# Final RMS norm rewritten: sum of squares on the tensor engine, early gain multiply on the vector engine, output stored in quarters

A Trainium2 kernel in raw Bass, reviewed for correctness before it was run.

## The reference

~~~python
import math
import jax, jax.numpy as jnp
from jax import lax
import numpy as np
D_MODEL = 1024
BATCH = 1
SEQ = 256
DEPTH = 2
N_MEM = 256
HEAD_DIM = 64
MIX_WIDTH = D_MODEL
MEM_HEADS = 4
MEM_WIDTH = MEM_HEADS * HEAD_DIM
MAIN_WIDTH = MIX_WIDTH - MEM_WIDTH
SB_HEADS = MAIN_WIDTH // HEAD_DIM
CONV_WIDTH = 3
D_FF = -(-8 * D_MODEL // (3 * 256)) * 256
N_A_LAYERS = DEPTH // 2
N_B_LAYERS = DEPTH - N_A_LAYERS
BLOCK_Q = 128
EPS = 1e-6
def rmsnorm(x, g):
    xf = x.astype(jnp.float32)
    y = xf * lax.rsqrt(jnp.mean(xf * xf, axis=-1, keepdims=True) + EPS)
    return (y * g.astype(jnp.float32)).astype(x.dtype)
def causal_short_conv(u, w):
    c = u.shape[-1]
    return lax.conv_general_dilated(
        u, w[:, None, :].astype(u.dtype), window_strides=(1,),
        padding=[(CONV_WIDTH - 1, 0)],
        dimension_numbers=("NWC", "WIO", "NWC"),
        feature_group_count=c)
def memory_cross_attention(q, mem_k, mem_v):
    scale = 1.0 / math.sqrt(HEAD_DIM)
    s = jnp.einsum("bshd,bmhd->bhsm", q.astype(jnp.float32), mem_k.astype(jnp.float32)) * scale
    p = jax.nn.softmax(s, axis=-1)
    o = jnp.einsum("bhsm,bmhd->bshd", p, mem_v.astype(jnp.float32))
    return o.astype(q.dtype)
def stick_breaking_attention(q, k, v):
    b, s_len, h, d = q.shape
    scale = 1.0 / math.sqrt(d)
    qh = jnp.transpose(q, (0, 2, 1, 3)).astype(jnp.float32)
    kh = jnp.transpose(k, (0, 2, 1, 3)).astype(jnp.float32)
    vh = jnp.transpose(v, (0, 2, 1, 3)).astype(jnp.float32)
    outs = []
    for blk in range(s_len // BLOCK_Q):
        start = blk * BLOCK_Q
        end = start + BLOCK_Q
        qb = qh[:, :, start:end]
        kb = kh[:, :, :end]
        vb = vh[:, :, :end]
        z = jnp.einsum("bhtd,bhsd->bhts", qb, kb) * scale
        t_idx = start + jnp.arange(BLOCK_Q)[:, None]
        s_idx = jnp.arange(end)[None, :]
        causal = s_idx < t_idx
        log_not = jnp.where(causal, jax.nn.log_sigmoid(-z), 0.0)
        tail = lax.cumsum(log_not, axis=3, reverse=True) - log_not
        log_a = jax.nn.log_sigmoid(z) + tail
        a = jnp.where(causal, jnp.exp(log_a), 0.0)
        outs.append(jnp.einsum("bhts,bhsd->bhtd", a, vb))
    o = jnp.concatenate(outs, axis=2)
    return jnp.transpose(o, (0, 2, 1, 3)).astype(q.dtype)
def swiglu(h, w_gate, w_up, w_down):
    return (jax.nn.silu(h @ w_gate) * (h @ w_up)) @ w_down
def first_inputs(seed: int = 0) -> dict:
    key = jax.random.key(seed)
    ks = jax.random.split(key, 16)
    f32 = jnp.float32
    def nrm(k, shape, fan_in):
        return jax.random.normal(k, shape, f32) * (fan_in ** -0.5)
    def gain(k, shape):
        return jnp.ones(shape, f32) + 0.02 * jax.random.normal(k, shape, f32)
    x = jax.random.normal(ks[0], (BATCH, SEQ, D_MODEL), f32)
    mem = jax.random.normal(ks[1], (BATCH, N_MEM, D_MODEL), f32)
    return {
        "x": x,
        "mem": mem,
        "mix_norm": gain(ks[2], (DEPTH, D_MODEL)),
        "a_in": nrm(ks[3], (N_A_LAYERS, D_MODEL, 3 * MAIN_WIDTH + MEM_WIDTH), D_MODEL),
        "conv_w": nrm(ks[4], (N_A_LAYERS, CONV_WIDTH, MAIN_WIDTH), CONV_WIDTH),
        "b_in": nrm(ks[5], (N_B_LAYERS, D_MODEL, MAIN_WIDTH + MEM_WIDTH), D_MODEL),
        "kv_norm": gain(ks[6], (D_MODEL,)),
        "w_kv_shared": nrm(ks[7], (D_MODEL, 2 * MAIN_WIDTH), D_MODEL),
        "w_mem_kv": nrm(ks[8], (DEPTH, D_MODEL, 2 * MEM_WIDTH), D_MODEL),
        "w_o": nrm(ks[9], (DEPTH, MIX_WIDTH, D_MODEL), MIX_WIDTH),
        "ffn_norm": gain(ks[10], (DEPTH, D_MODEL)),
        "w_gate": nrm(ks[11], (DEPTH, D_MODEL, D_FF), D_MODEL),
        "w_up": nrm(ks[12], (DEPTH, D_MODEL, D_FF), D_MODEL),
        "w_down": nrm(ks[13], (DEPTH, D_FF, D_MODEL), D_FF),
        "mem_norm": gain(ks[14], (D_MODEL,)),
        "final_norm": gain(ks[15], (D_MODEL,)),
    }
def first_block(x, mem, mix_norm, a_in, conv_w, b_in, kv_norm, w_kv_shared, w_mem_kv,
              w_o, ffn_norm, w_gate, w_up, w_down, mem_norm, final_norm):
    b, s_len, _ = x.shape
    m_len = mem.shape[1]
    mem_n = rmsnorm(mem, mem_norm)
    k_sh = None
    v_sh = None
    for i in range(DEPTH):
        h = rmsnorm(x, mix_norm[i])
        mkv = (mem_n @ w_mem_kv[i]).reshape(b, m_len, 2, MEM_HEADS, HEAD_DIM)
        mem_k, mem_v = mkv[:, :, 0], mkv[:, :, 1]
        if i < N_A_LAYERS:
            p = h @ a_in[i]
            b_gate = p[..., :MAIN_WIDTH]
            c_gate = p[..., MAIN_WIDTH:2 * MAIN_WIDTH]
            u = p[..., 2 * MAIN_WIDTH:3 * MAIN_WIDTH]
            q_mem = p[..., 3 * MAIN_WIDTH:]
            y_main = b_gate * causal_short_conv(c_gate * u, conv_w[i])
        else:
            j = i - N_A_LAYERS
            p = h @ b_in[j]
            q_sb = p[..., :MAIN_WIDTH].reshape(b, s_len, SB_HEADS, HEAD_DIM)
            q_mem = p[..., MAIN_WIDTH:]
            y_main = stick_breaking_attention(q_sb, k_sh, v_sh).reshape(b, s_len, MAIN_WIDTH)
        y_mem = memory_cross_attention(
            q_mem.reshape(b, s_len, MEM_HEADS, HEAD_DIM), mem_k, mem_v
        ).reshape(b, s_len, MEM_WIDTH)
        x = x + jnp.concatenate([y_main, y_mem], axis=-1) @ w_o[i]
        x = x + swiglu(rmsnorm(x, ffn_norm[i]), w_gate[i], w_up[i], w_down[i])
        if i == N_A_LAYERS - 1:
            kv = (rmsnorm(x, kv_norm) @ w_kv_shared).reshape(b, s_len, 2, SB_HEADS, HEAD_DIM)
            k_sh, v_sh = kv[:, :, 0], kv[:, :, 1]
    return rmsnorm(x, final_norm)
DEPTH_2 = 1
GRID_W = 64
CTX_LEN = 256
N_MOD = 6
SGU_WIDTH = 1024
SGU_CHUNK = 128
SGU_GROUPS = 8
SGU_GROUP_DIM = SGU_WIDTH // SGU_GROUPS
GLA_HEADS = 4
GLA_KEY_DIM = D_MODEL // 2
GLA_VAL_DIM = D_MODEL
GLA_HEAD_K = GLA_KEY_DIM // GLA_HEADS
GLA_HEAD_V = GLA_VAL_DIM // GLA_HEADS
GLA_RANK = 16
GLA_GATE_NORMALIZER = 16.0
GLA_CHUNK = 64
D_FF_2 = 2816
CONV_K = 3
IN_SPLITS = (SGU_WIDTH, SGU_WIDTH, GLA_KEY_DIM, GLA_VAL_DIM, D_MODEL, D_MODEL, GLA_KEY_DIM, GLA_VAL_DIM, 2 * GLA_RANK)
D_IN = sum(IN_SPLITS)
OFF_KVG = sum(IN_SPLITS[:6])
def _split(z, sizes):
    offs = [int(o) for o in np.cumsum(sizes)[:-1]]
    return jnp.split(z, offs, axis=-1)
def _rms_norm(x, g):
    xf = x.astype(jnp.float32)
    y = xf * lax.rsqrt(jnp.mean(xf * xf, axis=-1, keepdims=True) + EPS)
    return (y * g.astype(jnp.float32)).astype(x.dtype)
def _layer_norm(x, g, b):
    xf = x.astype(jnp.float32)
    mu = jnp.mean(xf, axis=-1, keepdims=True)
    var = jnp.mean(jnp.square(xf - mu), axis=-1, keepdims=True)
    y = (xf - mu) * lax.rsqrt(var + EPS)
    return (y * g.astype(jnp.float32) + b.astype(jnp.float32)).astype(x.dtype)
def _modulate(h, shift, scale):
    return h * (1 + scale) + shift
def _spatial_gating(u, vs, ln_g, ln_b, w_s, b_s):
    bsz, length, _ = u.shape
    n = length // SGU_CHUNK
    vn = _layer_norm(vs, ln_g, ln_b).reshape(bsz, n, SGU_CHUNK, SGU_GROUPS, SGU_GROUP_DIM)
    s = jnp.einsum('gpq,bnqgc->bnpgc', w_s, vn) + b_s.T[:, :, None]
    return u * s.reshape(bsz, length, SGU_WIDTH)
def _heads(a, hd):
    return a.reshape(a.shape[0], a.shape[1], GLA_HEADS, hd).astype(jnp.float32)
def _log_decay(lr, w2, b2):
    z = (lr @ w2 + b2).astype(jnp.float32)
    la = jax.nn.log_sigmoid(z) / GLA_GATE_NORMALIZER
    return la.reshape(lr.shape[0], lr.shape[1], GLA_HEADS, GLA_HEAD_K)
def _gla_direction(q, k, v, log_a, s0):
    bsz, t, h, _ = k.shape
    n = t // GLA_CHUNK
    def chunks(a):
        return a.reshape(bsz, n, GLA_CHUNK, h, a.shape[-1])
    k, v, log_a = chunks(k), chunks(v), chunks(log_a)
    b = jnp.cumsum(log_a, axis=2)
    b_last = b[:, :, -1:]
    k_dec = k * jnp.exp(b_last - b)
    cm = lambda a: jnp.moveaxis(a, 1, 0)
    xs_state = (cm(k_dec), cm(v), cm(jnp.exp(b_last[:, :, 0])))
    if q is None:
        def step_state(s, xs):
            kd, vv, dec = xs
            return dec[..., None] * s + jnp.einsum('bchk,bchv->bhkv', kd, vv), None
        s_final, _ = lax.scan(step_state, s0, xs_state)
        return None, s_final
    q = chunks(q)
    q_dec = q * jnp.exp(b)
    k_inv = k * jnp.exp(-b)
    mask = jnp.tril(jnp.ones((GLA_CHUNK, GLA_CHUNK), dtype=bool))
    scores = jnp.where(mask, jnp.einsum('bnchk,bnshk->bnhcs', q_dec, k_inv), 0.0)
    o_intra = jnp.einsum('bnhcs,bnshv->bnchv', scores, v)
    def step(s, xs):
        qd, kd, vv, dec = xs
        o = jnp.einsum('bchk,bhkv->bchv', qd, s)
        return dec[..., None] * s + jnp.einsum('bchk,bchv->bhkv', kd, vv), o
    s_final, o_inter = lax.scan(step, s0, (cm(q_dec),) + xs_state)
    o = o_intra + jnp.moveaxis(o_inter, 0, 1)
    return o.reshape(bsz, t, h, -1), s_final
def _gla_bidir(q, k, v, lr, w2, b2, s0f, s0b):
    la_f = _log_decay(lr[..., :GLA_RANK], w2[0], b2[0])
    la_b = _log_decay(lr[..., GLA_RANK:], w2[1], b2[1])
    flip = lambda a: None if a is None else a[:, ::-1]
    o_f, s_f = _gla_direction(q, k, v, la_f, s0f)
    o_b, s_b = _gla_direction(flip(q), flip(k), flip(v), flip(la_b), s0b)
    o = None if q is None else o_f + flip(o_b)
    return o, s_f, s_b
def _token_mixer(h, w_in, sgu_ln_g, sgu_ln_b, sgu_w, sgu_b, gla_w2, gla_b2, gla_norm_g,
                 w_br_a, w_br_b, w_o, s0f, s0b):
    z = h @ w_in
    u, vs, q, r, ga, gb, k, v, lr = _split(z, IN_SPLITS)
    a = _spatial_gating(jax.nn.gelu(u, approximate=False), jax.nn.gelu(vs, approximate=False),
                        sgu_ln_g, sgu_ln_b, sgu_w, sgu_b)
    qh = _heads(q, GLA_HEAD_K) * (GLA_HEAD_K ** -0.5)
    o, s_f, s_b = _gla_bidir(qh, _heads(k, GLA_HEAD_K), _heads(v, GLA_HEAD_V), lr, gla_w2, gla_b2, s0f, s0b)
    o = o * lax.rsqrt(jnp.mean(o * o, axis=-1, keepdims=True) + EPS)
    o = o.reshape(h.shape[0], h.shape[1], GLA_VAL_DIM) * gla_norm_g.astype(jnp.float32)
    ob = o.astype(h.dtype) * jax.nn.silu(r)
    merged = jax.nn.sigmoid(ga) * (a @ w_br_a) + jax.nn.sigmoid(gb) * (ob @ w_br_b)
    return merged @ w_o, s_f, s_b
def _context_states(hc, w_in, gla_w2, gla_b2, s0):
    k, v, lr = _split(hc @ w_in[:, OFF_KVG:], IN_SPLITS[6:])
    _, s_f, s_b = _gla_bidir(None, _heads(k, GLA_HEAD_K), _heads(v, GLA_HEAD_V), lr, gla_w2, gla_b2, s0, s0)
    return s_f, s_b
def _conv_ffn(h, rows, w_up, conv_w, conv_b, w_down):
    bsz, length, _ = h.shape
    a, val = _split(h @ w_up, (D_FF_2, D_FF_2))
    img = a.reshape(bsz, rows, length // rows, D_FF_2)
    a = lax.conv_general_dilated(img, conv_w[:, :, None, :], (1, 1), 'SAME',
                                 dimension_numbers=('NHWC', 'HWIO', 'NHWC'),
                                 feature_group_count=D_FF_2) + conv_b
    return (jax.nn.gelu(a.reshape(bsz, length, D_FF_2), approximate=False) * val) @ w_down
def second_inputs(seed: int = 0) -> dict:
    key = jax.random.key(seed)
    ks = jax.random.split(key, 32)
    def nrm(k, shape, scale):
        return jax.random.normal(k, shape, jnp.float32) * scale
    def gain(k, shape):
        return 1.0 + nrm(k, shape, 0.1)
    D = D_MODEL
    return {
        "x": nrm(ks[0], (BATCH, SEQ, D), 1.0),
        "c": nrm(ks[1], (BATCH, D), 1.0),
        "ctx": nrm(ks[2], (BATCH, CTX_LEN, D), 1.0),
        "c_ctx": nrm(ks[3], (D,), 1.0),
        "w_ada": nrm(ks[4], (DEPTH_2, D, N_MOD * D), 0.5 * D ** -0.5),
        "b_ada": nrm(ks[5], (DEPTH_2, N_MOD * D), 0.01),
        "norm1_g": gain(ks[6], (DEPTH_2, D)),
        "norm2_g": gain(ks[7], (DEPTH_2, D)),
        "w_in": nrm(ks[8], (DEPTH_2, D, D_IN), D ** -0.5),
        "sgu_ln_g": gain(ks[9], (DEPTH_2, SGU_WIDTH)),
        "sgu_ln_b": nrm(ks[10], (DEPTH_2, SGU_WIDTH), 0.01),
        "sgu_w": nrm(ks[11], (DEPTH_2, SGU_GROUPS, SGU_CHUNK, SGU_CHUNK), 0.5 * SGU_CHUNK ** -0.5),
        "sgu_b": gain(ks[12], (DEPTH_2, SGU_GROUPS, SGU_CHUNK)),
        "gla_w2": nrm(ks[13], (DEPTH_2, 2, GLA_RANK, GLA_KEY_DIM), GLA_RANK ** -0.5),
        "gla_b2": nrm(ks[14], (DEPTH_2, 2, GLA_KEY_DIM), 0.1),
        "gla_norm_g": gain(ks[15], (DEPTH_2, GLA_VAL_DIM)),
        "w_br_a": nrm(ks[16], (DEPTH_2, SGU_WIDTH, D), SGU_WIDTH ** -0.5),
        "w_br_b": nrm(ks[17], (DEPTH_2, GLA_VAL_DIM, D), GLA_VAL_DIM ** -0.5),
        "w_o": nrm(ks[18], (DEPTH_2, D, D), D ** -0.5),
        "ffn_w_up": nrm(ks[19], (DEPTH_2, D, 2 * D_FF_2), D ** -0.5),
        "ffn_conv_w": nrm(ks[20], (DEPTH_2, CONV_K, CONV_K, D_FF_2), 1.0 / CONV_K),
        "ffn_conv_b": nrm(ks[21], (DEPTH_2, D_FF_2), 0.01),
        "ffn_w_down": nrm(ks[22], (DEPTH_2, D_FF_2, D), D_FF_2 ** -0.5),
        "final_norm_g": gain(ks[23], (D,)),
    }
def second_block(x, c, ctx, c_ctx, w_ada, b_ada, norm1_g, norm2_g, w_in, sgu_ln_g, sgu_ln_b, sgu_w, sgu_b,
              gla_w2, gla_b2, gla_norm_g, w_br_a, w_br_b, w_o, ffn_w_up, ffn_conv_w, ffn_conv_b,
              ffn_w_down, final_norm_g):
    bsz, seq, _ = x.shape
    rows = seq // GRID_W
    s0 = jnp.zeros((bsz, GLA_HEADS, GLA_HEAD_K, GLA_HEAD_V), jnp.float32)
    for l in range(DEPTH_2):
        last = l == DEPTH_2 - 1
        sh1x, sc1x, g1x, sh2x, sc2x, g2x = jnp.split((jax.nn.silu(c) @ w_ada[l] + b_ada[l])[:, None, :], N_MOD, axis=-1)
        sh1c, sc1c, g1c, sh2c, sc2c, g2c = jnp.split(jax.nn.silu(c_ctx) @ w_ada[l] + b_ada[l], N_MOD, axis=-1)
        tm = (w_in[l], sgu_ln_g[l], sgu_ln_b[l], sgu_w[l], sgu_b[l], gla_w2[l], gla_b2[l], gla_norm_g[l],
              w_br_a[l], w_br_b[l], w_o[l])
        hc = _modulate(_rms_norm(ctx, norm1_g[l]), sh1c, sc1c)
        if last:
            s_f, s_b = _context_states(hc, w_in[l], gla_w2[l], gla_b2[l], s0)
        else:
            y_c, s_f, s_b = _token_mixer(hc, *tm, s0, s0)
        hx = _modulate(_rms_norm(x, norm1_g[l]), sh1x, sc1x)
        y_x, _, _ = _token_mixer(hx, *tm, s_f, s_b)
        x = x + g1x * y_x
        hx2 = _modulate(_rms_norm(x, norm2_g[l]), sh2x, sc2x)
        x = x + g2x * _conv_ffn(hx2, rows, ffn_w_up[l], ffn_conv_w[l], ffn_conv_b[l], ffn_w_down[l])
        if not last:
            ctx = ctx + g1c * y_c
            hc2 = _modulate(_rms_norm(ctx, norm2_g[l]), sh2c, sc2c)
            ctx = ctx + g2c * _conv_ffn(hc2, 1, ffn_w_up[l], ffn_conv_w[l], ffn_conv_b[l], ffn_w_down[l])
    return _rms_norm(x, final_norm_g)
def setup_inputs(seed=0):
    out = dict(first_inputs(seed))
    for name, value in second_inputs(seed + 1).items():
        if name != "x":
            out[name + "_2"] = value
    return out
def reference(
    x, mem, mix_norm, a_in, conv_w, b_in, kv_norm, w_kv_shared, w_mem_kv, w_o, ffn_norm, w_gate,
    w_up, w_down, mem_norm, final_norm, c_2, ctx_2, c_ctx_2, w_ada_2, b_ada_2, norm1_g_2,
    norm2_g_2, w_in_2, sgu_ln_g_2, sgu_ln_b_2, sgu_w_2, sgu_b_2, gla_w2_2, gla_b2_2,
    gla_norm_g_2, w_br_a_2, w_br_b_2, w_o_2, ffn_w_up_2, ffn_conv_w_2, ffn_conv_b_2,
    ffn_w_down_2, final_norm_g_2,
):
    x = first_block(
        x, mem, mix_norm, a_in, conv_w, b_in, kv_norm, w_kv_shared, w_mem_kv, w_o, ffn_norm,
        w_gate, w_up, w_down, mem_norm, final_norm,
    )
    return second_block(
        x, c_2, ctx_2, c_ctx_2, w_ada_2, b_ada_2, norm1_g_2, norm2_g_2, w_in_2, sgu_ln_g_2,
        sgu_ln_b_2, sgu_w_2, sgu_b_2, gla_w2_2, gla_b2_2, gla_norm_g_2, w_br_a_2, w_br_b_2,
        w_o_2, ffn_w_up_2, ffn_conv_w_2, ffn_conv_b_2, ffn_w_down_2, final_norm_g_2,
    )
_drawn_inputs = setup_inputs
def setup_inputs(seed=0):
    import zlib
    import numpy as np
    out = dict(_drawn_inputs(seed))
    spreads = {}
    factors = {'kv_norm': 17.176,
     'ffn_norm': 3.302,
     'mem_norm': 8.0,
     'final_norm': 2.761,
     'ctx_2': 3.027,
     'c_ctx_2': 4.365,
     'b_ada_2': 5.273,
     'sgu_ln_g_2': 26.73,
     'sgu_ln_b_2': 200.0,
     'sgu_b_2': 13.506,
     'gla_w2_2': 3.039,
     'gla_b2_2': 8.0,
     'gla_norm_g_2': 15.176,
     'ffn_conv_b_2': 64.0,
     'norm2_g_2': 5.302}
    for name, (base, spread) in spreads.items():
        noise = np.random.default_rng([zlib.crc32(name.encode()), seed]).standard_normal(out[name].shape)
        drawn = base * np.exp(spread * noise) if base else spread * noise
        out[name] = __import__('jax').numpy.asarray(drawn.astype(out[name].dtype))
    for name, factor in factors.items():
        out[name] = (out[name] * factor).astype(out[name].dtype)
    return out
~~~

## The kernel before

This version passed the check below.

Parts that the change does not touch are left out, as marked.

~~~python
from contextlib import ExitStack
from itertools import chain
import numpy as np
import concourse.bass as bass
from concourse import mybir
P = 128
D = 1024
KC = D // P
T = 256
TT = T // P
FF = 2816
FC = FF // P
HD = 64
MAIN = 768
MC = MAIN // P
SBH = MAIN // HD
MEMH = 4
NMOD = 48
GH = 4
GCH = 64
GN = T // GCH
ROWS, COLS = 4, 64
RANK = 16
STACK = 96
EPS = 1e-6
RING = 4
RAW = 6
# ... lines 28 to 30 left out
ACT = mybir.ActivationFunctionType
ALU = mybir.AluOpType
AX = mybir.AxisListType.X
FFN_SLOTS = 3 * FC
STAGES = [("mem_k0", 2), ("mem_v0", 2), ("a_q", 2), ("a_c", MC), ("a_u", MC), ("a_b", MC), ("w_o0", KC),
# ... lines 36 to 40 left out
AT, N_SLOTS = {}, 0
# ... lines 42 to 44 left out
CTX_MODS = 16
MODS_AFTER, MOD_ORDER = {}, []
# ... lines 47 to 54 left out
LOADS = []
# ... lines 56 to 58 left out
LOAD_OF = {_item: _i for _i, _item in enumerate(LOADS)}
assert len(LOADS) == N_SLOTS + NMOD
BANK_CYCLES = {"mem_k0": (0, 1), "a_q": (2, 3, 0, 1), "mem_k1": (2, 3), "b_qm": (2, 3, 0, 1), "ctx_lr": (0, 1),
# ... lines 62 to 73 left out
VEC_PARTS = [("mem_norm", 8), ("mix0", 8), ("mix1", 8), ("kv", 8), ("ffn0", 8), ("ffn1", 8), ("final", 8),
             ("norm1", 8), ("norm2", 8), ("final2", 8), ("conv", 3 * MC), ("b_ada", NMOD),
             ("gla_b2", 2 * GH), ("gla_g", 8), ("sgu_g", 8), ("sgu_b", 8), ("fconv", 9 * FC), ("fconv_b", FC), ("halves", 2)]
VEC_AT, VEC_N = {}, 0
# ... lines 78 to 80 left out
CHAINS = {
# ... lines 82 to 97 left out
SEMAPHORE = {name: chain for chain, names in CHAINS.items() for name in names}
class Signals:
    def __init__(self, nc, ctx, table):
        self.nc, self.ctx, self.table = nc, ctx, table
        self.sems, self.count, self.value = {}, {}, {}
    def sem(self, name):
        name = SEMAPHORE.get(name, name)
        if name not in self.sems:
            self.sems[name] = self.ctx.enter_context(self.nc.semaphore(name))
        return self.sems[name]
    def mark(self, name, *index, by=1):
        sem = SEMAPHORE.get(name, name)
        self.count[sem] = self.count.get(sem, 0) + by
# ... lines 111 to 147 left out
def build(nc, table, stream, vec, xT, memT, ctxT, c_rows, sq_consts, masks, scan_mask, sgu_bc, sgu_wT, gla_w2, out):
    pe, act, dve, pool, sp = nc.tensor, nc.scalar, nc.vector, nc.gpsimd, nc.sync
    with ExitStack() as ctx:
        def sb(name, shape, dt=F32):
            return ctx.enter_context(nc.sbuf_tensor(name, shape, dt))
# ... lines 153 to 157 left out
        X = sb("X", [P, KC, T])
        H = (sb("H_hi", [P, KC, T], F32R), sb("H_lo", [P, KC, T], F32R))
        Y = (sb("Y_hi", [P, KC, T], F32R), sb("Y_lo", [P, KC, T], F32R))
        SQ = sb("SQ", [P, KC, T])
        RS = sb("RS", [P, 2, T])
        G = [(sb(f"G_hi{i}", [P, T], F32R), sb(f"G_lo{i}", [P, T], F32R)) for i in range(2)]
        GF = sb("GF", [P, T])
# ... lines 165 to 167 left out
        V = sb("V", [P, VEC_N])
        MOD = sb("MOD", [P, NMOD, 2])
        GS = sb("GS", [P, 3, KC])
        CROW = sb("CROW", [P, D])
        EPS_COL = sb("EPS_COL", [P, 1])[:]
        small = sb("small", [P, 64])
        W2 = sb("W2", [P, 512])
        LR = sb("LR", [P, T])
        CTX_LR = sb("CTX_LR", [P, T], F32R)
        with ExitStack() as shared:
            ARENA = shared.enter_context(nc.sbuf_tensor("ARENA", [P, 24832], F32))
        sb("below", [P, 8192])
        W2S, X_LR = sb("W2S", [P, 2, 512], F32R), sb("X_LR", [P, T], F32R)
        LRS = [CTX_LR[0:STACK], X_LR[0:STACK]]
        sb("between", [P, 15488 - 8192 - 1024 - T])
        CX_lo, CX_hi = sb("CX_lo", [P, KC, T], F32R), sb("CX_hi", [P, KC, T], F32R)
        CX = (CX_hi, CX_lo)
# ... lines 185 to 194 left out
        PS = ctx.enter_context(nc.psum_tensor("PS", [P, 8, 512], F32))
        IDENT, ONES, TRI = (consts[:, k * P:(k + 1) * P] for k in range(3))
        causal = mask_sb[:, 0]
        MEM = area(0, KC, T)
        KM = [area(19712 + 512 * l, 2, T) for l in range(2)]
        VM = [area(20736 + 512 * l, TT, 256) for l in range(2)]
        CTX_ROW = area(2560, D)
        QP = area(0, 2, T)
        CG, CU, CV = area(1024, MC, T), area(5120, MC, T + 2), area(6784, MC, T)
        KS, VS, QB1 = area(21760, MC, T), area(23296, TT, MAIN), area(0, KC, T)
        QM = [QP, QB1[:, MC:KC]]
        EXS, PTS = [area(8448, 8, T), area(11392, 8, T)], [area(10496, 4, 512), area(13440, 4, 512)]
        Y_MEM = [Y, H]
        NB = 3 * P
        HG = 2
        NG = SBH // HG
        IN_FLIGHT = 3
        ZS, LN = area(2048, IN_FLIGHT * HG, NB), area(4352, IN_FLIGHT * HG, NB)
        AM, FMASK = area(6656, SBH, NB), area(11264, P)
        CTX, CSQ = area(15488, KC, T), area(17536, KC, T)
        SB, WS = area(20736, KC, P), area(23808, KC, P)
        HALVES, PAIR = area(21760, 2, P), area(22016, KC, 32)
        UB, VSB = area(21760, KC, T), area(10240, TT, D)
        RB, GA, GB = area(8192, KC, T), area(4096, KC, T), area(0, KC, T)
        KB = [area(14336, GH, T), area(0, GH, T)]
        VB = [area(12288, TT, D), area(2048, TT, D)]
        QB, QD = area(1024, GH, T), area(14336, 2, GH, T)
        KI, KD = area(4096, 2, GH, T), area(6144, 2, GH, T)
        CKI, CKD = KI, KD
        ST = [area(at, 2 * GH, 256) for at in (16384, 18432, 12288)]
        ST_LAST = [CROW[:, k * 256:(k + 1) * 256] for k in range(GH)] + [W2[:, 0:256], W2[:, 256:512],
                                                                        RS[:, 0], RS[:, 1]]
        SC = KD
        SCF = SC.rearrange("p d h (t c) -> p d (h t) c", t=TT)
        LA = SQ[:].rearrange("p (d h) t -> p d h t", d=2)
        KDT = SQ[:].rearrange("p c (a t) -> p (c a) t", a=2)
        RS4 = QD[:, 0]
        DEC = small[:, 32:64].rearrange("p (d h n) -> p d h n", d=2, h=GH)
        IMGS = area(0, 2, ROWS + 2, COLS + 2)
        OUT = area(0, KC, T)
        H2, Y2 = Y, H
        RS_COLS = small[:, 32:34]
        RS_OF = {"mem0": RS[:, 1], "mix0": RS[:, 0], "mix1": RS[:, 0], "ctx": LR[:], "out": RS[:, 0]}
        def gain(name, c):
            at = VEC_AT[name] + c
            return V[:, at:at + 1]
        SH1, SC1, G1, SH2, SC2, G2 = (lambda c, b=0, k=k: MOD[:, 8 * k + c, b:b + 1] for k in range(6))
        def state(m, i):
            return ST[m][:, i] if m < GN - 1 else ST_LAST[i]
        def conv_sum(j):
            return PS[:, 2 * (j % 2), T:2 * T].rearrange("p (r c) -> p r c", r=ROWS)
        def up_product(j):
            return PS[:, 2 * (j % 2) + 1, T:2 * T]
        def in_flight(g):
            g = g % IN_FLIGHT
            return slice(g * HG, (g + 1) * HG)
        def stick_schedule(group, kept):
            live, g, age = [], 0, 2
            while live or g < NG:
                live = [x for x in live if next(x, "end") != "end"]
                age += 1
                if g < NG and age >= 2 and kept() > g:
                    live.append(group(g))
                    next(live[-1])
                    g, age = g + 1, 0
                yield
        def sync_program():
            sp.dma_start(consts[:], sq_consts).then_inc(*mark("consts_in", by=16))
            sp.dma_start(V[:], vec).then_inc(*mark("vec_in", by=16))
            sp.dma_start(MEM[:, 0:4], memT[:, 0:4]).then_inc(*mark("mem_half0", by=16))
            for i, (kind, n) in enumerate(LOADS):
                if i >= RAW:
                    sp.wait_ge(*past(*freed(i - RAW)))
                sp.dma_start(raw[i % RAW][:], stream[i]).then_inc(*mark(f"loaded{i % RAW}", kind, n, by=16))
                if (kind, n) == ("slot", 0):
                    sp.dma_start(MEM[:, 4:8], memT[:, 4:8]).then_inc(*mark("mem_half1", by=16))
                if (kind, n) == ("slot", 1):
                    sp.dma_start(X[:], xT).then_inc(*mark("x_in", by=16))
                if (kind, n) == ("slot", AT["a_c"]):
                    sp.dma_start(CROW[:], c_rows[:, 0]).then_inc(*mark("c_in", 0, by=16))
                    sp.dma_start(CTX_ROW, c_rows[:, 1]).then_inc(*mark("c_in", 1, by=16))
                if (kind, n) == ("slot", AT["ffn0"] + 24):
                    sp.wait_ge(*past("added", 0, KC - 1))
                    sp.dma_start(MEM, memT).then_inc(*mark("mem_in", by=16))
                if (kind, n) == ("slot", AT["a_c"] + 4):
                    sp.dma_start(CTX, ctxT).then_inc(*mark("ctx_in", by=16))
            for half in range(2):
                cs = slice(4 * half, 4 * half + 4)
                sp.wait_ge(*past("final", 4 * half + 3))
                sp.dma_start(out[:, cs], OUT[:, cs]).then_inc(*mark("stored", half, by=16))
            sp.wait_ge(*past("stored", 1))
        def pe_program():
            n = 0
            emptied = {}
            def claim(*banks):
                for b in banks:
                    for s in emptied.pop(b, ()):
                        pe.wait_ge(*past(*s))
            def mm3(o, wh, wl, xh, xl, start, stop):
                pe.matmul(o, wh, xh, start=start, stop=False, skip_group_check=True)
                pe.matmul(o, wh, xl, start=False, stop=False, skip_group_check=True)
                return pe.matmul(o, wl, xh, start=False, stop=stop, skip_group_check=True)
            def mm(o, w, x, start=True, stop=True):
                return pe.matmul(o, w, x, start=start, stop=stop, skip_group_check=True)
            def slot():
                pe.wait_ge(*past(lo_by(n), n))
                return n % RING
            def tall(o, h, ready=None, order=range(KC)):
                nonlocal n
                r = slot()
                for k in order:
                    if ready:
                        pe.wait_ge(*past(*ready[k]))
                    w = slice(k * P, (k + 1) * P)
                    last = mm3(o, w_hi[r][:, w], w_lo[r][:, w], h[0][:, k], h[1][:, k], k == order[0], k == order[-1])
                last.then_inc(*mark("used", n))
                n += 1
            def wide(outs, h, width, part):
# ... lines 313 to 315 left out
                for kk in range(per):
                    k = part * per + kk
                    w = slice(kk * width, (kk + 1) * width)
                    for t, o in enumerate(outs):
                        tk = slice(t * P, (t + 1) * P)
                        mm(o, h[0][:, k, tk], w_hi[r][:, w], k == 0, False)
                        mm(o, h[1][:, k, tk], w_hi[r][:, w], False, False)
                        last = mm(o, h[0][:, k, tk], w_lo[r][:, w], False, k == KC - 1)
                last.then_inc(*mark("used", n))
                n += 1
            def project(stage, count, h, release, side=None, ready=None, steps=1, order=range(KC)):
                assert n == AT[stage], (stage, n)
                for i in range(count):
                    b = bank_of(n)
                    claim(b)
                    tall(PS[:, b, 0:T], h, ready if i == 0 else None, order=order)
                    emptied[b] = [release(i)]
                    if side:
                        side.step(steps)
            def project_tokens(stage, width, h, banks, release, side, steps=1):
                assert n == AT[stage], (stage, n)
                claim(*banks)
                for part in range(KC * width // D):
                    wide([PS[:, b, 0:width] for b in banks], h, width, part)
# ... lines 340 to 343 left out
            def nothing(count):
                for _ in range(count):
                    yield
            def quarters(tag, at=SQ, b=4):
                claim(b)
                for k in range(KC):
                    if k % 2 == 0:
                        pe.wait_ge(*past("sq_dve" if tag == "mem0" else "sq", tag, k // 2))
                    row = 32 * (k % 4)
                    last = mm(PS[row:row + 32, b, 0:T], ONES[:, 0:32], at[:, k], k < 4, k >= 4)
                last.then_inc(*mark("quarters", tag))
            def sum_quarters(tag, b=4):
                pe.wait_ge(*past("quartered", tag))
                mm(PS[:, b, 0:T], ONES, RS_OF[tag]).then_inc(*mark("sum", tag))
                emptied[b] = [("rs", tag)]
            def sum_squares(tag, at=SQ, b=4):
                quarters(tag, at, b)
                sum_quarters(tag, b)
            def residual_sum(l):
                claim(4)
                pe.wait_ge(*past("sq_sum", l, KC - 1))
                mm(PS[:, 4, 0:T], ONES, SQ[:, 0]).then_inc(*mark("sum", f"res{l}"))
                emptied[4] = [("rs", f"res{l}")]
            def memory_attention(l):
# ... lines 368 to 493 left out
            def block1_end():
# ... lines 495 to 498 left out
                for k in range(KC):
                    if k % 2 == 0:
                        pe.wait_ge(*past("sq", "final", k // 2))
                    row = 32 * (k % 4)
                    last = mm(PS[row:row + 32, 4, 0:T], PAIR[:, k], SQ[:, k], k < 4, k >= 4)
                last.then_inc(*mark("quarters", "final"))
                yield from pace.to(6)
                pe.wait_ge(*past("quartered", "final"))
                for i in range(2):
                    last = mm(PS[:, 4 + i, 0:T], HALVES[:, i], RS[:, 0])
                last.then_inc(*mark("sum", "final"))
                emptied[4] = [("rs_ln", "final")]
                emptied[5] = [("norm_square",)]
# ... lines 512 to 567 left out
            def linear_attention():
# ... lines 569 to 625 left out
                for hh in range(GH):
# ... lines 627 to 634 left out
                    if hh % 2:
                        last.then_inc(*mark("sum", f"head{hh // 2}"))
                        emptied[3] = [("rs", f"head{hh // 2}")]
            H_of = [H, H2, H2]
            def launch_norms():
# ... lines 640 to 645 left out
                yield
                pe.wait_ge(*past("rs", "mem0"))
                claim(4)
                for t in range(TT):
# ... lines 650 to 668 left out
            def mix1_norm():
                quarters("mix1")
                yield
                sum_quarters("mix1")
            side = Side(mix1_norm())
            project("mem_k1", 2, Y, lambda i: ("km", 1, i), side, [norm_low("mem1", k) for k in range(KC)])
            project_tokens("mem_v1", 256, Y, (0, 1), ("vm", 1), side)
            project("b_qm", 2, H, lambda i: ("qm", 1, i), None, [norm_low("mix1", k) for k in range(KC)])
            kept = 0
            side = Side(memory_attention(1), both(stick_schedule(stick_group, lambda: kept), stick_outputs()))
            project("b_q", MC, H, lambda i: ("q", i), side, None, 2)
            kv_ready = [norm_low("kv", k) for k in range(KC)]
            for i in range(MC):
                b = bank_of(n)
                claim(b)
                tall(PS[:, b, 0:T], Y, kv_ready if i == 0 else None)
                emptied[b] = [("k", i)]
# ... lines 686 to 688 left out
            project_tokens("kv_v1", 256, Y, (2, 3), ("vs", 1), side)
            project("ctx_lr", 1, CX, lambda i: ("lr_lo", 0), side, [norm_low("ctx", k) for k in range(KC)])
            project("ctx_k", GH, CX, lambda i: ("kb", 0, i), side)
            side.finish()
# ... lines 693 to 709 left out
            project_tokens("vs0", 512, H2, (0, 1), ("vsb", 0), side)
            project_tokens("vs1", 512, H2, (2, 3), ("vsb", 1), side)
            project("r", KC, H2, lambda i: ("r", i), side)
            project("ga", KC, H2, lambda i: ("ga", i), side)
            project("gb", KC, H2, lambda i: ("gb", i), side)
            project("br_a", KC, Y2, lambda i: ("br_a", i), side, [("sg_lo", c // 2) for c in range(KC)])
            side.finish()
            project("br_b", KC, H2, lambda i: ("br_b", i), None, [("ob_lo", c // 2) for c in range(KC)])
            project("w_o2", KC, Y2, lambda i: ("added", 2, i), None, [("merged_lo", i) for i in range(KC)])
            residual_sum(2)
            def conv_gate_up(j, ready=None):
                p = j % 2
                claim(2 * p)
                assert n == gate_slot(2, j)
                tall(PS[:, 2 * p, 0:T], H2, ready)
                emptied[2 * p] = [("gelu", j)]
                claim(2 * p + 1)
                tall(PS[:, 2 * p + 1, 0:T], H2)
                emptied[2 * p + 1] = [("g_lo", 2, j)]
            conv_gate_up(0, [norm_low("norm2", k) for k in range(KC)])
            conv_gate_up(1)
            for j in range(2, FC):
                conv_gate_up(j)
                down(2, j - 2)
            down(2, FC - 2)
            down(2, FC - 1)
            assert n == N_SLOTS
            sum_squares("out")
        def act_program():
            n = 0
            def exp_set():
                act.preload_act_table_set("natural_log_exp_and_others")
            def fill():
                nonlocal n
                if n >= N_SLOTS:
                    return
                at = raw_of("slot", n)
                act.wait_ge(*past(f"loaded{at}", "slot", n))
                if n >= RING:
                    act.wait_ge(*past("used", n - RING))
                act.activation(w_hi[n % RING][:], raw[at][:], ACT.Copy).then_inc(*mark("hi", n))
                n += 1
            def squares(tag, src, ready, at=SQ):
                for c in range(0, KC, 2):
                    if ready:
                        act.wait_ge(*past(*ready[c // 2]))
                    act.activation(at[:, c:c + 2], src[:, c:c + 2], ACT.Square).then_inc(*mark("sq", tag, c // 2))
            def power(tag, dst, src, scale, ready):
                act.wait_ge(*past(*ready))
                act.activation(dst, src, ACT.Ln, bias=EPS_COL, scale=scale).then_inc(*mark("rs_ln", tag))
                act.wait_ge(*past("rs_ln", tag))
                act.activation(dst, dst, ACT.Exp, scale=-0.5).then_inc(*mark("rs", tag))
            def copy_quarters(tag, b=4):
                act.wait_ge(*past("quarters", tag))
                act.activation(RS_OF[tag], PS[:, b, 0:T], ACT.Copy).then_inc(*mark("quartered", tag))
            def inverse_rms(tag, b=4):
                if tag in RS_OF:
                    power(tag, RS_OF[tag], PS[:, b, 0:T], 1.0 / (32 * D), ("sum", tag))
                else:
                    power(tag, RS[:, 0], PS[:, b, 0:T], 1.0 / D, ("sum", tag))
            def norm_his(tag, dst, shift=None, via=SQ):
                for c in range(KC + 1):
                    if c:
# ... lines 773 to 846 left out
            def residual_square(l, into=None, g=None):
                def then(i):
                    act.wait_ge(*past("added", l, i))
                    act.activation(SQ[:, i], X[:, i], ACT.Square).then_inc(*mark("res_sq", l, i))
                    if into is not None:
                        act.activation(into[0][:, i], X[:, i], ACT.Copy, scale=g(i)).then_inc(*mark("h_hi", l, i))
# ... lines 853 to 915 left out
            def block1_end():
                pace = Pace()
                squares("final", X, [("x_add", 1, c) for c in range(KC // 2)])
                yield from pace.to(4)
                act.wait_ge(*past("quarters", "final"))
                act.activation(RS[:, 0], PS[:, 4, 0:T], ACT.Copy).then_inc(*mark("quartered", "final"))
                yield from pace.to(6)
                act.wait_ge(*past("sum", "final"))
                act.activation(LR[:], PS[:, 4, 0:T], ACT.Ln, bias=EPS_COL,
                               scale=1.0 / (16 * D)).then_inc(*mark("rs_ln", "final"))
                act.wait_ge(*past("rs_ln", "final"))
                act.activation(RS[:, 1], LR[:], ACT.Exp, scale=-1.0).then_inc(*mark("rs_square", "final"))
                act.activation(RS[:, 0], LR[:], ACT.Exp, scale=-0.5).then_inc(*mark("rs", "final"))
                act.wait_ge(*past("norm_square"))
                act.activation(RS[:, 1], RS[:, 1], ACT.Ln, bias=EPS_COL,
                               scale=1.0 / (16 * D)).then_inc(*mark("rs_ln", "norm1"))
                act.wait_ge(*past("rs_ln", "norm1"))
                act.activation(RS[:, 1], RS[:, 1], ACT.Exp, scale=-0.5).then_inc(*mark("rs", "norm1"))
                yield from pace.to(8)
                yield from norm_his("norm1", H2, lambda c: SH1(c))
            def rank_weights():
                act.wait_ge(*past("second_in", 2))
                for d in range(2):
                    act.activation(W2S[0:STACK, d], W2[0:STACK], ACT.Copy,
                                   scale=gain("halves", d)[0:STACK]).then_inc(*mark("w2_hi", d))
                yield
            def log_decays(s, tmp, pace):
                for d in range(2):
                    yield from pace.to(2 + d)
                    act.wait_ge(*past("decay_z", s, d))
                    for hh in range(GH):
                        act.activation(tmp[:, d, hh], PS[:, 4 + 2 * d + hh // 2, (hh % 2) * T:(hh % 2 + 1) * T],
                                       ACT.Abs, bias=gain("gla_b2", d * GH + hh)).then_inc(*mark("decay_abs", s, d, hh))
                    act.wait_ge(*past("decay_abs", s, d, GH - 1))
                    act.activation(tmp[:, d], tmp[:, d], ACT.Exp, scale=-1.0).then_inc(*mark("decay_exp", s, d))
# ... lines 951 to 1041 left out
            for half in range(2):
                act.wait_ge(*past(f"mem_half{half}"))
                for k in range(4 * half, 4 * half + 4):
                    act.activation(Y[0][:, k], MEM[:, k], ACT.Copy,
                                   scale=gain("mem_norm", k)).then_inc(*mark("norm_hi", "mem0", k))
                fill()
            act.wait_ge(*past("x_in"))
# ... lines 1049 to 1068 left out
            def conv_first(i):
                act.wait_ge(*past("cu", i))
                act.activation(CV[:, i], CU[:, i, 0:T], ACT.Copy,
                               scale=gain("conv", i)).then_inc(*mark("conv0", i))
            def gated_hi(i):
                act.wait_ge(*past("gated", i))
# ... lines 1075 to 1114 left out
            act.wait_ge(*past("so", MC - 1))
            act.dma_start(SB, sgu_bc).then_inc(*mark("late_in", 0, by=16))
            act.dma_start(WS, sgu_wT).then_inc(*mark("late_in", 1, by=16))
            project("w_o1", KC, left, then=residual_square(1, H2, lambda c: gain("ffn1", c)))
            inverse_rms("res1")
            act.preload_act_table(ACT.Silu)
# ... lines 1121 to 1152 left out
            def conv_gate(j):
                b = 2 * (j % 2)
                img = PS[:, b, 0:T].rearrange("p (r c) -> p r c", r=ROWS)
                act.wait_ge(*past("used", gate_slot(2, j)))
                act.wait_ge(*past("taps", j - 2, 7) if j > 1 else past("img_zero"))
                act.activation(IMGS[:, j % 2, 1:ROWS + 1, 1:COLS + 1], img, ACT.Copy).then_inc(*mark("img", j))
                act.activation(conv_sum(j), img, ACT.Identity, bias=gain("fconv_b", j),
                               scale=gain("fconv", j + 4 * FC)).then_inc(*mark("conv_mid", j))
            def conv_value(j):
                act.wait_ge(*past("taps", j, 7))
                if j:
                    act.wait_ge(*past("hidden", 2, j - 1))
                act.activation(GF[:], PS[:, 2 * (j % 2), T:2 * T], ACT.Gelu).then_inc(*mark("gelu", j))
            for j in range(FC):
                conv_gate(j)
                if j:
                    conv_value(j - 1)
                fill()
                fill()
                if j:
                    hidden(2, j - 1)
                if j > 1:
                    fill()
            conv_value(FC - 1)
            fill()
            hidden(2, FC - 1)
            fill()
            exp_set()
            squares("out", X, [("x_add", 2, c) for c in range(KC // 2)])
            copy_quarters("out")
            inverse_rms("out")
        def dve_program():
            n = 0
            def fill():
                nonlocal n
                if n < N_SLOTS and lo_by(n) == "lo_dve":
                    dve.wait_ge(*past("hi", n))
                    dve.tensor_tensor(w_lo[n % RING][:], raw[raw_of("slot", n)][:], w_hi[n % RING][:],
                                      ALU.subtract).then_inc(*mark("lo_dve", n))
                for a in MODS_AFTER.get(n, ()):
                    modulation(a)
                n += 1
            def modulation(a):
                at = raw_of("mod", a)
                dve.wait_ge(*past(f"loaded{at}", "mod", a))
                if a == 0:
                    dve.wait_ge(*past("c_silu", 1))
                    dve.wait_ge(*past("sum", "res0"))
                if a < CTX_MODS:
                    if a:
                        dve.wait_ge(*past("mod_dot", a - 1, 1))
                    dve.scalar_tensor_tensor(SQ[:, 0:4].rearrange("p c t -> p (c t)"), raw[at][:], 1.0, CTX_ROW,
                                             ALU.mult, ALU.mult,
                                             accum_out=MOD[:, a, 1:2]).then_inc(*mark("mod_dot", a, 1))
                    dve.wait_ge(*past("mod_dot", a, 1))
                dve.scalar_tensor_tensor(raw[at][:], raw[at][:], 1.0, CROW[:], ALU.mult, ALU.mult,
                                         accum_out=MOD[:, a, 0:1]).then_inc(*mark("mod_dot", a, 0))
                if a % KC == KC - 1:
                    k, both = a // KC, 2 if a < CTX_MODS else 1
                    group, at = slice(KC * k, KC * k + KC), VEC_AT["b_ada"] + KC * k
                    dve.wait_ge(*past("mod_dot", a, 0))
                    dve.tensor_tensor(MOD[:, group, 0:both], MOD[:, group, 0:both],
                                      V[:, at:at + KC].unsqueeze(2).to_broadcast([P, KC, both]),
                                      ALU.add).then_inc(*mark("mod", k))
            def norms(tag, src, g, rs, dst, shift=None, via=SQ):
                dve.wait_ge(*past("rs", rs[0]))
                for c in range(KC + 1):
# ... lines 1220 to 1263 left out
            def memory_attention(l):
                EX = EXS[l]
# ... lines 1266 to 1311 left out
            def ffn(l, tail=None):
                dve.wait_ge(*past("rs", f"res{l}"))
                for j in range(FC):
# ... lines 1315 to 1317 left out
                    if j:
                        dve.wait_ge(*past("hidden", l, j - 1))
                    dve.tensor_tensor(GF[:], PS[:, 2 * p, 0:T], RS[:, 0], ALU.mult).then_inc(*mark("gate", l, j))
                    if j:
                        fill()
# ... lines 1323 to 1402 left out
            def kv_norm():
                dve.wait_ge(*past("norm_hi", "mix1", KC - 1))
                dve.wait_ge(*past("norm_lo_dve", "mix1", KC - 1))
                yield from norms("kv", X, lambda c: gain("kv", c), ("mix1", RS[:, 0]), Y)
            def memory_norm():
# ... lines 1408 to 1431 left out
            def block1_end():
                pace = Pace()
                add_down(1)
                yield from pace.to(6)
                dve.wait_ge(*past("sum", "final"))
                dve.wait_ge(*past("rs_square", "final"))
                dve.tensor_tensor(RS[:, 1], PS[:, 5, 0:T], RS[:, 1], ALU.mult).then_inc(*mark("norm_square"))
                dve.wait_ge(*past("rs", "norm1"))
                dve.tensor_tensor(RS[:, 1], RS[:, 0], RS[:, 1], ALU.mult).then_inc(*mark("rs_both"))
                yield from pace.to(8)
                dve.wait_ge(*past("rs_both"))
# ... lines 1443 to 1636 left out
            for half in range(2):
                dve.wait_ge(*past(f"mem_half{half}"))
                for k in range(4 * half, 4 * half + 4):
                    dve.wait_ge(*past("norm_hi", "mem0", k))
                    dve.scalar_tensor_tensor(Y[1][:, k], MEM[:, k], gain("mem_norm", k), Y[0][:, k], ALU.mult,
                                             ALU.subtract).then_inc(*mark("norm_lo_dve", "mem0", k))
                fill()
            for c in range(0, KC, 2):
                dve.tensor_tensor(SQ[:, c:c + 2], MEM[:, c:c + 2], MEM[:, c:c + 2],
                                  ALU.mult).then_inc(*mark("sq_dve", "mem0", c // 2))
            fill()
            fill()
# ... lines 1649 to 1653 left out
            fill()
            dve.wait_ge(*past("rs", "mem0"))
            for i in range(2):
                dve.wait_ge(*past("used", AT["mem_k0"] + i))
# ... lines 1658 to 1712 left out
            side.finish()
            project("w_o1", KC, residual(1), then=residual_low(1, H2, lambda c: gain("ffn1", c)))
            ffn(1, Side(pair_weights()))
            side = Side(block1_end())
# ... lines 1717 to 1747 left out
            dve.wait_ge(*past("gs", 2))
            whole(norms("norm2", X, lambda c: GS[:, 2, c:c + 1], ("res2", RS[:, 0]), H2, lambda c: SH2(c)))
            dve.memset(IMGS, 0.0).then_inc(*mark("img_zero"))
            def conv_taps(j):
                dve.wait_ge(*past("conv_mid", j))
                for m, t in enumerate((0, 1, 2, 3, 5, 6, 7, 8)):
                    r0, c0 = t // 3, t % 3
                    if m:
                        dve.wait_ge(*past("taps", j, m - 1))
                    dve.scalar_tensor_tensor(conv_sum(j), IMGS[:, j % 2, r0:r0 + ROWS, c0:c0 + COLS],
                                             gain("fconv", j + t * FC), conv_sum(j), ALU.mult,
                                             ALU.add).then_inc(*mark("taps", j, m))
            def conv_value(j):
                dve.wait_ge(*past("gelu", j))
                dve.wait_ge(*past("used", up_slot(2, j)))
                dve.tensor_tensor(up_product(j), PS[:, 2 * (j % 2) + 1, 0:T], GF[:],
                                  ALU.mult).then_inc(*mark("hidden", 2, j))
            for j in range(FC):
                if j:
                    conv_value(j - 1)
                fill()
                conv_taps(j)
                fill()
                if j:
                    hidden_low(2, j - 1)
                if j > 1:
                    fill()
            conv_value(FC - 1)
            fill()
            hidden_low(2, FC - 1)
            fill()
            dve.wait_ge(*past("mod", 5))
            add_down(2, lambda c: G2(c))
            dve.wait_ge(*past("rs", "out"))
            for c in range(KC):
                dve.scalar_tensor_tensor(OUT[:, c], X[:, c], gain("final2", c), RS[:, 0], ALU.mult,
                                         ALU.mult).then_inc(*mark("final", c))
        def pool_program():
            n = 0
            def fill():
                nonlocal n
                if n < N_SLOTS and lo_by(n) == "lo_pool":
                    pool.wait_ge(*past("hi", n))
                    pool.tensor_tensor(w_lo[n % RING][:], raw[raw_of("slot", n)][:], w_hi[n % RING][:],
                                       ALU.subtract).then_inc(*mark("lo_pool", n))
                n += 1
            def fills(count, side=None, steps=1):
                for _ in range(count):
                    fill()
                    if side:
                        side.step(steps)
            def nothing(count):
                for _ in range(count):
                    yield
            def square_sum(l, i):
                pool.wait_ge(*past("res_sq", l, i))
                if i > 1:
                    pool.wait_ge(*past("sq_sum", l, i - 1))
                if i:
                    pool.tensor_tensor(SQ[:, 0], SQ[:, 0], SQ[:, i], ALU.add).then_inc(*mark("sq_sum", l, i))
            def output_projection(l, side=None):
                for i in range(KC):
                    if i == KC - 1:
                        square_sum(l, i)
# ... lines 1812 to 1816 left out
            def ffn(l):
                for j in range(FC):
                    pool.wait_ge(*past("silu", l, j))
                    pool.tensor_tensor(GF[:], GF[:], RS[:, 0], ALU.mult).then_inc(*mark("silu_rs", l, j))
                    fills(2)
                    if j > 1:
# ... lines 1823 to 1825 left out
            for i, (dst, src) in enumerate(((mask_sb[:], masks), (scan_m[:], scan_mask), (W2[0:STACK], gla_w2))):
                pool.dma_start(dst, src).then_inc(*mark("second_in", i, by=16))
            fills(8)
            fills(2 + 3 * MC)
# ... lines 1830 to 1839 left out
            def linear_attention():
# ... lines 1841 to 1844 left out
                for half in range(2):
# ... lines 1846 to 1848 left out
                    for hh in (2 * half, 2 * half + 1):
                        two = slice(2 * hh, 2 * hh + 2)
                        pool.tensor_tensor(RB[:, two], RB[:, two], RS4[:, hh:hh + 1].to_broadcast([P, 2, T]),
                                           ALU.mult).then_inc(*mark("r_scaled", hh))
# ... lines 1853 to 1887 left out
def layout(i):
# ... lines 1889 to 1932 left out
    return {
# ... lines 1934 to 1937 left out
        "gla_w2": np.tile(w2.reshape(2 * RANK, 512), (STACK // (2 * RANK), 1)),
    }
def kernel(**inputs):
# ... lines 1941 to 1944 left out
    for _ in range(2):
        nc = bacc.Bacc("TRN2", target_bir_lowering=False, num_devices=1, dynamic_dma_scratch_size=1024)
        args = [nc.dram_tensor(k, a.shape, mybir.dt.from_np(a.dtype), kind="ExternalInput").ap()
                for k, a in arrays.items()]
        out = nc.dram_tensor("outT", (P, KC, T), F32, kind="ExternalOutput").ap()
# ... lines 1950 to 1954 left out
~~~

## The change

The change shortens the kernel's tail after the last down projection. The sum of squares for the output norm becomes one chain of eight ones-matmuls in PSUM bank 4, so the quarter copy and the second matmul go away. While the tensor and scalar engines work out the inverse RMS, the vector engine multiplies X by the final gain into OUT. It then scales two chunks per instruction by the inverse RMS, and each pair is stored as soon as it is ready.

~~~diff
--- before.py
+++ after.py
@@ -233,9 +233,9 @@
         IMGS = area(0, 2, ROWS + 2, COLS + 2)
         OUT = area(0, KC, T)
         H2, Y2 = Y, H
         RS_COLS = small[:, 32:34]
-        RS_OF = {"mem0": RS[:, 1], "mix0": RS[:, 0], "mix1": RS[:, 0], "ctx": LR[:], "out": RS[:, 0]}
+        RS_OF = {"mem0": RS[:, 1], "mix0": RS[:, 0], "mix1": RS[:, 0], "ctx": LR[:], }
         def gain(name, c):
             at = VEC_AT[name] + c
             return V[:, at:at + 1]
         SH1, SC1, G1, SH2, SC2, G2 = (lambda c, b=0, k=k: MOD[:, 8 * k + c, b:b + 1] for k in range(6))
@@ -277,13 +277,13 @@
                     sp.wait_ge(*past("added", 0, KC - 1))
                     sp.dma_start(MEM, memT).then_inc(*mark("mem_in", by=16))
                 if (kind, n) == ("slot", AT["a_c"] + 4):
                     sp.dma_start(CTX, ctxT).then_inc(*mark("ctx_in", by=16))
-            for half in range(2):
-                cs = slice(4 * half, 4 * half + 4)
-                sp.wait_ge(*past("final", 4 * half + 3))
-                sp.dma_start(out[:, cs], OUT[:, cs]).then_inc(*mark("stored", half, by=16))
-            sp.wait_ge(*past("stored", 1))
+            for q in range(KC // 2):
+                cs = slice(2 * q, 2 * q + 2)
+                sp.wait_ge(*past("final", q))
+                sp.dma_start(out[:, cs], OUT[:, cs]).then_inc(*mark("stored", q, by=16))
+            sp.wait_ge(*past("stored", KC // 2 - 1))
         def pe_program():
             n = 0
             emptied = {}
             def claim(*banks):
@@ -733,9 +733,14 @@
                 down(2, j - 2)
             down(2, FC - 2)
             down(2, FC - 1)
             assert n == N_SLOTS
-            sum_squares("out")
+            claim(4)
+            for k in range(KC):
+                if k % 2 == 0:
+                    pe.wait_ge(*past("sq", "out", k // 2))
+                last = mm(PS[:, 4, 0:T], ONES, SQ[:, k], k == 0, k == KC - 1)
+            last.then_inc(*mark("sum", "out"))
         def act_program():
             n = 0
             def exp_set():
                 act.preload_act_table_set("natural_log_exp_and_others")
@@ -1178,9 +1183,8 @@
             hidden(2, FC - 1)
             fill()
             exp_set()
             squares("out", X, [("x_add", 2, c) for c in range(KC // 2)])
-            copy_quarters("out")
             inverse_rms("out")
         def dve_program():
             n = 0
             def fill():
@@ -1777,12 +1781,16 @@
             hidden_low(2, FC - 1)
             fill()
             dve.wait_ge(*past("mod", 5))
             add_down(2, lambda c: G2(c))
+            for c in range(KC):
+                dve.tensor_scalar(OUT[:, c], X[:, c], gain("final2", c), None, ALU.mult).then_inc(*mark("weighted", c))
             dve.wait_ge(*past("rs", "out"))
-            for c in range(KC):
-                dve.scalar_tensor_tensor(OUT[:, c], X[:, c], gain("final2", c), RS[:, 0], ALU.mult,
-                                         ALU.mult).then_inc(*mark("final", c))
+            dve.wait_ge(*past("weighted", KC - 1))
+            for q in range(KC // 2):
+                two = slice(2 * q, 2 * q + 2)
+                dve.tensor_tensor(OUT[:, two], OUT[:, two], RS[:, 0:1].to_broadcast([P, 2, T]),
+                                  ALU.mult).then_inc(*mark("final", q))
         def pool_program():
             n = 0
             def fill():
                 nonlocal n
~~~

## The check

The check is the build for the chip, then a run in the instruction-level simulator with its race detector on. The run must end, and the outputs must be finite and agree with the reference within bounds. The ways it can end:

A. it passes
B. a data race: two accesses to the same memory (SBUF, PSUM or DRAM) that nothing orders, a PSUM bank conflict among them
C. a semaphore race: a wait that different increments can meet, or an increment or clear that is not ordered with a wait and can change what the wait sees
D. deadlock or hang: instructions wait on each other for ever, whether the build finds the cycle, the simulator stops, or the run times out
E. NaN or inf turns up in an output or on the way
F. wrong values: finite, but they differ from the reference by more than the check allows
G. a read of memory that was never written or still holds another tile's data, or an access out of bounds
H. the build refuses the kernel: no space, an operand or instruction that the hardware rules do not allow, or a check of the builder such as low-precision accumulation
I. the chip stops the program with an error

## The review, before the run

**X between `add_down(2, ...)` and `weighted` (highest risk).** The vector engine writes X in `add_down(2, lambda c: G2(c))` and marks `x_add`. The next instructions are `dve.tensor_scalar(OUT[:, c], X[:, c], gain("final2", c), None, ALU.mult)` for c = 0..7. They read those same X chunks, and no wait stands between.

Before the change, the first later reader of X on this engine came after `dve.wait_ge(*past("rs", "out"))`. That wait closed the chain `x_add` → `sq` → `sum` → `rs` → DVE. Now the `rs` wait comes after the eight reads, and so does `past("weighted", KC - 1)`.

Program order on the vector engine is not a data fence: the Trainium skill's VectorE page says the DRAIN does not make a same-engine read-after-write safe. The kernel follows that rule everywhere else:
- `conv_taps` waits on `past("taps", j, m - 1)` before every tap after the first.
- `modulation` waits on `mod_dot` before reusing its operands.
- `block1_end` waits on `rs_both`.
- The gpsimd `square_sum` waits on its own `sq_sum`.
- The new code itself waits on `weighted` before reading OUT back.

With pair c of X written by `x_add(2, c)`, the last pair, X[:, 6:8], is read by `weighted` 6 and 7. About six vector instructions lie between. On silicon that distance would probably hide the hazard. A detector that orders accesses by semaphores sees a write and a read of X that nothing orders. The body of `add_down` is not shown. A closing wait on its own `x_add` would make this safe, but no earlier caller visible here needed one. `block1_end` calls `add_down(1)` and then proceeds to waits on other engines.

**OUT over IMGS.** OUT is `area(0, KC, T)` and IMGS covers its first 792 columns. The last IMGS readers are the taps of j = FC-1. ACT waits on `past("taps", j, 7)` before `gelu`, and DVE waits on `gelu` in `conv_value(FC - 1)`. The taps have therefore completed before OUT is written. Safe.

**PSUM bank 4.** `claim(4)` stays, and the k = 0 matmul waits on `("sq", "out", 0)`, which follows `x_add(2, 0)`. The old code also made its first bank 4 write at that point. The matmul now writes all 128 rows instead of 32, but the first pair is already drained. `start` is set only at k = 0 and `stop` only at k = 7, so there is one accumulation group. ACT reads the bank after `("sum", "out")`. Safe.

**Scale.** With `"out"` removed from `RS_OF`, `inverse_rms` takes the `1.0 / D` branch into `RS[:, 0]`. The eight full-ones matmuls give the plain sum in every partition. The old `1/(32*D)` matched the 32-fold replication of the quarters, so both forms agree.

**OUT read-back.** `past("weighted", KC - 1)` precedes the in-place `final` multiplies, and `RS[:, 0]` is read after the `rs` wait. Safe.

**Counts.** `final` is marked four times, and sync waits on q = 0..3. Four stores raise `stored` to 64, and the only wait on it is for that full total. `quartered` for `"out"` loses both its marker and its waiter. No deadlock or ambiguous wait appears.

**Shapes and dtypes.** `RS[:, 0:1].to_broadcast([P, 2, T])` has the form already used on `RS4`. SQ and ONES already meet in `residual_sum`. Splitting the gain and the RMS factor into two instructions moves at most rounding. The new name `weighted` may cost one more semaphore, which is a small risk.

The place that deserves the least trust is the unguarded read of X in the `weighted` loop.

Chances: A 0.23, B 0.68, C 0.02, D 0.01, E 0.01, F 0.01, G 0.01, H 0.03, I 0.00.

Forecast: B.

## The result

The version failed with a data race.

~~~text
RaceCondition: Single-core race (core 0)
READ(X) without proper synchronization with prior op WRITE(X) which is DVE instruction #1216, but this READ is only synchronized with DVE instructions through #1215.
Prior Instruction I-15246 : DVE TensorScalarPtr wait:S[down_pair]>=7 out=[dt.float32@X_set:[[2048, 128], [1, 256]]] in=[dt.float32@PS_set+2048:[[4096, 128], [1, 256]], dt.float32@MOD_set+80:[[96, 128], [1, 1]], dt.float32@X_set:[[2048, 128], [1, 256]]] op0=AluOpType.mult reverse0=False op1=AluOpType.add reverse1=False apply_transpose=False is_tensor_scalar_addr=False is_scalar_tensor_tensor=True is_tensor_tensor_scan=False negate_second_output=False  update:S[x_added]++1
Current Instruction I-15257 : DVE TensorScalarPtr out=[dt.float32@ARENA_set:[[24832, 128], [1, 256]]] in=[dt.float32@X_set:[[2048, 128], [1, 256]], dt.float32@V_set+72:[[400, 128], [1, 1]]] op0=AluOpType.mult reverse0=False op1=AluOpType.bypass reverse1=False apply_transpose=False is_tensor_scalar_addr=False is_scalar_tensor_tensor=False is_tensor_tensor_scan=False negate_second_output=False  update:S[weighted]++1
~~~

## The repair

A later version passed the same check. Against the failing version:

~~~diff
--- before.py
+++ after.py
@@ -1777,18 +1777,20 @@
                 if j > 1:
                     fill()
             conv_value(FC - 1)
             fill()
             hidden_low(2, FC - 1)
             fill()
             dve.wait_ge(*past("mod", 5))
             add_down(2, lambda c: G2(c))
             for c in range(KC):
+                if c % 2 == 0:
+                    dve.wait_ge(*past("x_add", 2, c // 2))
                 dve.tensor_scalar(OUT[:, c], X[:, c], gain("final2", c), None, ALU.mult).then_inc(*mark("weighted", c))
             dve.wait_ge(*past("rs", "out"))
             dve.wait_ge(*past("weighted", KC - 1))
             for q in range(KC // 2):
                 two = slice(2 * q, 2 * q + 2)
                 dve.tensor_tensor(OUT[:, two], OUT[:, two], RS[:, 0:1].to_broadcast([P, 2, T]),
                                   ALU.mult).then_inc(*mark("final", q))
         def pool_program():
             n = 0
~~~

## Why

**The fault.** In the vector engine's program, `add_down(2, lambda c: G2(c))` writes the final X. The new loop follows at once with `dve.tensor_scalar(OUT[:, c], X[:, c], gain("final2", c), None, ALU.mult)`. Nothing between the two makes the vector engine wait for its own writes to X. Both sides run on the same engine, and this check does not accept program order there as synchronization.

**Reading the message.** The offsets count elements, and they identify both instructions.

- The prior write adds into X at offset 0 and reads `MOD_set+80`. `G2(c)` is `MOD[:, 40 + c, 0:1]` with two entries per index, so 80 is c = 0. Its PSUM input at 2048 is 4 × 512, the start of bank 4. It is the add for chunk 0, and it increments `x_added`.
- The current read takes X at offset 0 and writes ARENA at offset 0, which is `OUT[:, 0]`. Its gain is at `V_set+72`. `final2` is the tenth part of `VEC_PARTS`, after nine parts of eight columns, so it starts at 72. It is the first trip, c = 0, and it increments `weighted` without any wait.

The write is vector instruction #1216, and the read is ordered only after instructions through #1215. The add waits on `down_pair`, so it is ordered after what that signal carries, but that wait cannot cover the add itself. That #1215 is the last vector result the tensor engine had consumed is likely from the structure. The lines of `add_down` are left out, so it is not settled.

**Why the previous version passed.** After `add_down(2, ...)`, its first read of X on this engine came after `dve.wait_ge(*past("rs", "out"))`. That signal closed a chain:

1. The scalar engine's squares wait on `("x_add", 2, c)` for all four pairs.
2. The tensor engine's sum waits on the squares, by way of `quarters` and `quartered`.
3. The scalar engine's `rs` waits on the sum.

When that wait passed, every write to X had completed. The change moved the reads of X in front of it, and the order that `rs` had given as a side effect was lost. The new `past("weighted", KC - 1)` stands after the reads of X, so it orders the OUT read-back and not those reads.

**The repair.** The two added lines are `if c % 2 == 0:` and `dve.wait_ge(*past("x_add", 2, c // 2))`. The wait runs for c = 0, 2, 4 and 6 and covers pairs 0 to 3, each before the two reads of that pair. The signal comes from the completion of the add instructions, and the scalar engine already relies on it for the same pairs. This is a real ordering of the read after the write, so it cures the race and does not merely silence the check. It also keeps the intended overlap, since the gain multiply still stands before the `rs` wait.

Nothing else differs between the failing and the repaired version. The single sum chain in bank 4, the `1/D` scale, the four-part store and the paired final multiply all stayed and passed. They had nothing to do with the failure.

A single wait on `("x_add", 2, KC // 2 - 1)` before the loop should also suffice (not run). How the two writes of a pair map onto one `x_add` index is not visible, but the passing run shows that the wait covers both chunks. How many further races the failing version held is not known, because the message names only one.

## On a chip

Probably only the checker objects here: the Trainium skill's VectorE page measured stale same-engine reads between consecutive instructions, and found that one intervening vector instruction removed them. If the eight adds run in chunk order, as the code suggests, seven vector instructions lie between each write and its read. That is an observation at a distance and not a guarantee, and no chip run is shown.

## The review in hindsight

The forecast was right, and so was the cause. The deciding step was asking what the old `rs` wait had ordered besides `RS`, and seeing that X was now read before that wait with no wait on `x_add`. Checking the surrounding code for the same-engine rule (`conv_taps`, `modulation`, `rs_both`) supported it.

There is one small flaw. The review took each `x_add` index to be one write of two chunks and counted "About six vector instructions" for the last pair. The message shows the reported add covering a single chunk of 256 columns, and the report falls on chunk 0, the first unguarded read. The body of `add_down` is left out, so the width could not be read there, and the conclusion did not depend on it.

## What to carry to other kernels

When a read is moved ahead of a wait, list everything that wait had ordered, including results of the reader's own engine that came back to it through other engines. Each producer that loses its cover must be ordered again, by its own wait, by one that implies it, or, for a producer on the reader's own engine, by an explicit drain. On the vector engine, code order between a write and a later read is not synchronization for the race detector. Here a wait on the producer's completion signal, placed just before the read, kept the early multiply ahead of the `rs` wait and restored the order.
